# Start of the hybrid layer: the input RMS-norm statistic moved to token rows, first projections and PSUM banks rearranged, closing unread matmuls replaced

A Trainium2 kernel in Tile, reviewed for correctness before it was run.

## The reference

~~~python
import math
import jax, jax.numpy as jnp
from jax import lax
import numpy as np
D_MODEL = 1024
BATCH = 1
SEQ = 256
DEPTH = 1
D_MIX = D_MODEL
N_MIXERS = 4
GROUP_W = D_MIX // N_MIXERS
CONF_KERNEL = 31
CONF_GROUPS = 4
GN_EPS = 1e-5
SCONV_KERNEL = 3
ATT_HEADS = 4
HEAD_DIM = GROUP_W // ATT_HEADS
MOBA_BLOCK = 256
MOBA_TOP_K = 3
Q_BLOCK = 128
LRU_BLOCKS = 4
LRU_BLOCK_W = GROUP_W // LRU_BLOCKS
LRU_CONV = 4
LRU_C = 8.0
D_FF = 4 * D_MODEL
RMS_EPS = 1e-6
CONF_COLS = 2 * GROUP_W
SC_COLS = 3 * GROUP_W
ATT_COLS = 3 * GROUP_W
LRU_COLS = 2 * GROUP_W
IN_COLS = CONF_COLS + SC_COLS + ATT_COLS + LRU_COLS
kernel_name = "hybrid_parallel_groups_moba_rglru_conv"
def rms_norm(x, g):
    xf = x.astype(jnp.float32)
    y = xf * lax.rsqrt(jnp.mean(xf * xf, axis=-1, keepdims=True) + RMS_EPS)
    return (y * g.astype(jnp.float32)).astype(x.dtype)
def causal_depthwise_conv(x, w):
    k_w, c = w.shape
    return lax.conv_general_dilated(
        x, w[:, None, :].astype(x.dtype), window_strides=(1,), padding=[(k_w - 1, 0)],
        dimension_numbers=("NWC", "WIO", "NWC"), feature_group_count=c)
def group_norm_channels(x, g, b):
    bsz, s, c = x.shape
    xf = x.astype(jnp.float32).reshape(bsz, s, CONF_GROUPS, c // CONF_GROUPS)
    mu = jnp.mean(xf, axis=-1, keepdims=True)
    var = jnp.mean(jnp.square(xf - mu), axis=-1, keepdims=True)
    y = ((xf - mu) * lax.rsqrt(var + GN_EPS)).reshape(bsz, s, c)
    return (y * g.astype(jnp.float32) + b.astype(jnp.float32)).astype(x.dtype)
def conformer_conv_mixer(u, dw_w, dw_b, gn_g, gn_b):
    val, gate = jnp.split(u, 2, axis=-1)
    z = val * jax.nn.sigmoid(gate)
    z = causal_depthwise_conv(z, dw_w) + dw_b
    z = group_norm_channels(z, gn_g, gn_b)
    return jax.nn.silu(z)
def short_conv_mixer(u, conv_w):
    b_gate, c_gate, xs = jnp.split(u, 3, axis=-1)
    return b_gate * causal_depthwise_conv(c_gate * xs, conv_w)
def block_diag(x, w, b):
    bsz, s, c = x.shape
    xg = x.reshape(bsz, s, LRU_BLOCKS, LRU_BLOCK_W)
    return jnp.einsum("bsgi,gij->bsgj", xg, w).reshape(bsz, s, c) + b
def rglru_mixer(u, conv_w, conv_b, wa, ba, wx, bx, lam):
    xr, gate = jnp.split(u, 2, axis=-1)
    xc = causal_depthwise_conv(xr, conv_w) + conv_b
    r = jax.nn.sigmoid(block_diag(xc, wa, ba).astype(jnp.float32))
    i = jax.nn.sigmoid(block_diag(xc, wx, bx).astype(jnp.float32))
    log_a = -LRU_C * r * jax.nn.softplus(-lam.astype(jnp.float32))
    a = jnp.exp(log_a)
    mult = jnp.sqrt(-jnp.expm1(2.0 * log_a))
    bterm = mult * (i * xc.astype(jnp.float32))
    def combine(e1, e2):
        a1, b1 = e1
        a2, b2 = e2
        return a1 * a2, a2 * b1 + b2
    _, h = lax.associative_scan(combine, (a, bterm), axis=1)
    return (h * jax.nn.gelu(gate.astype(jnp.float32))).astype(u.dtype)
def moba_attention(u):
    bsz, s, _ = u.shape
    q, k, v = jnp.split(u.astype(jnp.float32), 3, axis=-1)
    q = q.reshape(bsz, s, ATT_HEADS, HEAD_DIM).transpose(0, 2, 1, 3) * (HEAD_DIM ** -0.5)
    k = k.reshape(bsz, s, ATT_HEADS, HEAD_DIM)
    v = v.reshape(bsz, s, ATT_HEADS, HEAD_DIM)
    nb = -(-s // MOBA_BLOCK)
    pad = nb * MOBA_BLOCK - s
    kp = jnp.pad(k, ((0, 0), (0, pad), (0, 0), (0, 0)))
    vp = jnp.pad(v, ((0, 0), (0, pad), (0, 0), (0, 0)))
    kb = kp.reshape(bsz, nb, MOBA_BLOCK, ATT_HEADS, HEAD_DIM).transpose(0, 3, 1, 2, 4)
    vb = vp.reshape(bsz, nb, MOBA_BLOCK, ATT_HEADS, HEAD_DIM).transpose(0, 3, 1, 2, 4)
    slopes = 2.0 ** (-8.0 * jnp.arange(1, ATT_HEADS + 1, dtype=jnp.float32) / ATT_HEADS)
    kmean = jnp.mean(kb, axis=3)
    gate = jnp.einsum("bhsd,bhnd->bhsn", q, kmean)
    q_blk = jnp.arange(s) // MOBA_BLOCK
    past = jnp.arange(nb)[None, :] < q_blk[:, None]
    gate = jnp.where(past, gate, -jnp.inf)
    topk = max(min(MOBA_TOP_K, nb - 1), 1)
    _, idx = lax.top_k(gate, topk)
    nq = s // Q_BLOCK
    q_c = q.reshape(bsz, ATT_HEADS, nq, Q_BLOCK, HEAD_DIM).transpose(0, 2, 1, 3, 4)
    q_c = q_c.reshape(bsz * nq, ATT_HEADS, Q_BLOCK, HEAD_DIM)
    i_c = idx.reshape(bsz, ATT_HEADS, nq, Q_BLOCK, topk).transpose(0, 2, 1, 3, 4)
    i_c = i_c.reshape(bsz * nq, ATT_HEADS, Q_BLOCK, topk)
    b_ids = jnp.repeat(jnp.arange(bsz), nq)
    n_ids = jnp.tile(jnp.arange(nq), bsz)
    hh = jnp.arange(ATT_HEADS)[:, None, None]
    offs = jnp.arange(MOBA_BLOCK)
    def one_block(args):
        qc, ic, b, n = args
        kbb = kb[b]
        vbb = vb[b]
        t = n * Q_BLOCK + jnp.arange(Q_BLOCK)
        own = (n * Q_BLOCK) // MOBA_BLOCK
        k_own = kbb[:, own]
        v_own = vbb[:, own]
        s_pos = own * MOBA_BLOCK + offs
        d_own = (t[:, None] - s_pos[None, :]).astype(jnp.float32)
        s_own = jnp.einsum("hqd,hkd->hqk", qc, k_own) - slopes[:, None, None] * d_own
        s_own = jnp.where(d_own >= 0, s_own, -jnp.inf)
        kg = kbb[hh, ic]
        vg = vbb[hh, ic]
        sel_pos = ic[..., None] * MOBA_BLOCK + offs
        d_sel = (t[None, :, None, None] - sel_pos).astype(jnp.float32)
        s_sel = jnp.einsum("hqd,hqjkd->hqjk", qc, kg) - slopes[:, None, None, None] * d_sel
        s_sel = jnp.where((ic < own)[..., None], s_sel, -jnp.inf)
        scores = jnp.concatenate([s_sel.reshape(ATT_HEADS, Q_BLOCK, topk * MOBA_BLOCK), s_own], axis=-1)
        p = jax.nn.softmax(scores, axis=-1)
        p_sel = p[..., : topk * MOBA_BLOCK].reshape(ATT_HEADS, Q_BLOCK, topk, MOBA_BLOCK)
        p_own = p[..., topk * MOBA_BLOCK:]
        return (jnp.einsum("hqjk,hqjkd->hqd", p_sel, vg)
                + jnp.einsum("hqk,hkd->hqd", p_own, v_own))
    out = lax.map(one_block, (q_c, i_c, b_ids, n_ids))
    out = out.reshape(bsz, nq, ATT_HEADS, Q_BLOCK, HEAD_DIM).transpose(0, 1, 3, 2, 4)
    return out.reshape(bsz, s, GROUP_W).astype(u.dtype)
def setup_inputs(seed: int = 0) -> dict:
    key = jax.random.key(seed)
    ks = jax.random.split(key, 24)
    f32 = jnp.float32
    def nrm(k, shape, scale):
        return jax.random.normal(k, shape, f32) * scale
    def gain(k, shape):
        return 1.0 + 0.05 * jax.random.normal(k, shape, f32)
    u = jax.random.uniform(ks[20], (DEPTH, GROUP_W), f32, 0.9, 0.999)
    base = u ** (1.0 / LRU_C)
    lru_lam = jnp.log(base) - jnp.log1p(-base)
    return {
        "x": jax.random.normal(ks[0], (BATCH, SEQ, D_MODEL), f32),
        "pre_mix_g": gain(ks[1], (DEPTH, D_MODEL)),
        "w_in": nrm(ks[2], (DEPTH, D_MODEL, IN_COLS), D_MODEL ** -0.5),
        "conf_dw_w": nrm(ks[3], (DEPTH, CONF_KERNEL, GROUP_W), CONF_KERNEL ** -0.5),
        "conf_dw_b": nrm(ks[4], (DEPTH, GROUP_W), 0.02),
        "conf_gn_g": gain(ks[5], (DEPTH, GROUP_W)),
        "conf_gn_b": nrm(ks[6], (DEPTH, GROUP_W), 0.02),
        "sconv_w": nrm(ks[7], (DEPTH, SCONV_KERNEL, GROUP_W), SCONV_KERNEL ** -0.5),
        "lru_conv_w": nrm(ks[8], (DEPTH, LRU_CONV, GROUP_W), LRU_CONV ** -0.5),
        "lru_conv_b": nrm(ks[9], (DEPTH, GROUP_W), 0.02),
        "lru_wa": nrm(ks[10], (DEPTH, LRU_BLOCKS, LRU_BLOCK_W, LRU_BLOCK_W), LRU_BLOCK_W ** -0.5),
        "lru_ba": nrm(ks[11], (DEPTH, GROUP_W), 0.02),
        "lru_wx": nrm(ks[12], (DEPTH, LRU_BLOCKS, LRU_BLOCK_W, LRU_BLOCK_W), LRU_BLOCK_W ** -0.5),
        "lru_bx": nrm(ks[13], (DEPTH, GROUP_W), 0.02),
        "lru_lam": lru_lam,
        "w_out": nrm(ks[14], (DEPTH, D_MIX, D_MODEL), D_MIX ** -0.5),
        "post_mix_g": gain(ks[15], (DEPTH, D_MODEL)),
        "pre_mlp_g": gain(ks[16], (DEPTH, D_MODEL)),
        "mlp_w1": nrm(ks[17], (DEPTH, D_MODEL, D_FF), D_MODEL ** -0.5),
        "mlp_w2": nrm(ks[18], (DEPTH, D_FF, D_MODEL), D_FF ** -0.5),
        "post_mlp_g": gain(ks[19], (DEPTH, D_MODEL)),
    }
def reference(x, pre_mix_g, w_in, conf_dw_w, conf_dw_b, conf_gn_g, conf_gn_b, sconv_w,
              lru_conv_w, lru_conv_b, lru_wa, lru_ba, lru_wx, lru_bx, lru_lam, w_out,
              post_mix_g, pre_mlp_g, mlp_w1, mlp_w2, post_mlp_g):
    splits = [CONF_COLS, CONF_COLS + SC_COLS, CONF_COLS + SC_COLS + ATT_COLS]
    for l in range(DEPTH):
        h = rms_norm(x, pre_mix_g[l])
        u = h @ w_in[l]
        u_conf, u_sc, u_att, u_lru = jnp.split(u, splits, axis=-1)
        y_a = conformer_conv_mixer(u_conf, conf_dw_w[l], conf_dw_b[l], conf_gn_g[l], conf_gn_b[l])
        y_b = short_conv_mixer(u_sc, sconv_w[l])
        y_c = moba_attention(u_att)
        y_d = rglru_mixer(u_lru, lru_conv_w[l], lru_conv_b[l], lru_wa[l], lru_ba[l],
                          lru_wx[l], lru_bx[l], lru_lam[l])
        y = jnp.concatenate([y_a, y_b, y_c, y_d], axis=-1) @ w_out[l]
        x = x + rms_norm(y, post_mix_g[l])
        h = rms_norm(x, pre_mlp_g[l])
        m = jnp.square(jax.nn.relu(h @ mlp_w1[l])) @ mlp_w2[l]
        x = x + rms_norm(m, post_mlp_g[l])
    return x
_drawn_inputs = setup_inputs
def setup_inputs(seed=0):
    import zlib
    import numpy as np
    out = dict(_drawn_inputs(seed))
    spreads = {}
    factors = {'conf_dw_b': 3.614, 'conf_gn_b': 7.267, 'lru_ba': 59.076, 'lru_bx': 35.296}
    for name, (base, spread) in spreads.items():
        noise = np.random.default_rng([zlib.crc32(name.encode()), seed]).standard_normal(out[name].shape)
        drawn = base * np.exp(spread * noise) if base else spread * noise
        out[name] = __import__('jax').numpy.asarray(drawn.astype(out[name].dtype))
    for name, factor in factors.items():
        out[name] = (out[name] * factor).astype(out[name].dtype)
    return out
~~~

## The kernel before

This version passed the check below.

~~~python
from collections import deque
from contextlib import ExitStack
import concourse.bass as bass
import concourse.tile as tile
from concourse import mybir
from concourse.masks import make_identity
from concourse._compat import with_exitstack
F32 = mybir.dt.float32
F32R = mybir.dt.float32r
BF16 = mybir.dt.bfloat16
AF = mybir.ActivationFunctionType
ALU = mybir.AluOpType
AX = mybir.AxisListType
PSUM = bass.MemoryType.PSUM
P = 128
S = 256
D = 1024
KT = D // P
NW = 2048
WARM = 12
RMS_EPS = 1e-6
GN_EPS = 1e-5
CK, SK, LK = 31, 3, 4
HEADS = 4
HD = 64
SLOPES = [2.0 ** (-8.0 * (h + 1) / HEADS) for h in range(HEADS)]
C_CW, C_CB, C_GG, C_GB, C_SW = 0, 31, 32, 33, 34
C_LW, C_LB, C_BA, C_BX, C_LAM = 37, 41, 42, 43, 44
NPAR = 45
C_PRE = 2 * NPAR
C_MLP = C_PRE + KT
PCOLS = C_MLP + KT
HEAD = (("x0", "w0"), ("x1", "w1"), ("x2", "x3", "w2"), ("x4", "x5", "w3"), ("x6", "x7", "w4"), ("w5", "w6"), ("w7",))
HOFF = {b: PCOLS + i * S for i, b in enumerate(sum(HEAD, ()))}
HCOLS = PCOLS + 2 * KT * S
class InOrder:
    def __init__(self, tc, engine):
        self.tc, self.engine = tc, engine
    def __getattr__(self, name):
        f = getattr(self.engine, name)
        def issue(*args, **kwargs):
            ins = f(*args, **kwargs)
            return self.tc.keep_in_program_order(ins)
        return issue
@with_exitstack
def hybrid_layer(ctx, tc, x, head, win, wout, w1, w2, gates, rows, out):
    nc = tc.nc
    V, A, G, T, Q = (InOrder(tc, e) for e in (nc.vector, nc.scalar, nc.gpsimd, nc.tensor, nc.sync))
    cst = ctx.enter_context(tc.tile_pool(name="cst", bufs=1))
    wts = ctx.enter_context(tc.tile_pool(name="wts", bufs=4))
    big = ctx.enter_context(tc.tile_pool(name="big", bufs=1))
    few = ctx.enter_context(tc.tile_pool(name="few", bufs=2))
    wk_ctx = tc.tile_pool(name="wk", bufs=1)
    wk = wk_ctx.__enter__()
    pacc = ctx.enter_context(tc.tile_pool(name="pacc", bufs=1, space=PSUM))
    pmm = ctx.enter_context(tc.tile_pool(name="pmm", bufs=2, space=PSUM))
    psm = ctx.enter_context(tc.tile_pool(name="psm", bufs=2, space=PSUM))
    def sm(name):
        return psm.tile([P, 512], F32, tag="sm", name=name)
    def mm(name):
        return pmm.tile([P, 512], F32, tag="mm", name=name)
    seq = [("in", c) for c in (0, 1, 8, 5, 6, 7, 9, 3, 4, 2)]
    seq += [("out", c) for c in (3, 2, 1, 0)]
    seq += [("w1", 0)]
    for c in range(1, 16):
        seq += [("w1", c), ("w2", c - 1)]
    seq += [("w2", 15)]
    src = {"in": win, "out": wout, "w1": w1, "w2": w2}
    raw, hi, lo = {}, {}, {}
    def new_raw(n):
        k = seq[n]
        raw[k] = wts.tile([P, NW], F32, tag="raw", name=f"raw_{k[0]}{k[1]}")
        return raw[k], src[k[0]][k[1]]
    def load(n, parts=1):
        if n < len(seq):
            w, d = new_raw(n)
            for i in range(parts):
                c = slice(i * NW // parts, (i + 1) * NW // parts)
                Q.dma_start(w[:, c], d[:, c])
    def part(i, parts):
        return slice(i * NW // parts, (i + 1) * NW // parts)
    def split_hi(n, i=0, parts=1):
        if n < len(seq):
            k = seq[n]
            if i == 0:
                hi[k] = wts.tile([P, NW], F32R, tag="hi", name=f"hi_{k[0]}{k[1]}")
            c = part(i, parts)
            A.activation(hi[k][:, c], raw[k][:, c], AF.Copy)
    def split_lo(n, i=0, parts=1):
        if n < len(seq):
            k = seq[n]
            if i == 0:
                lo[k] = wts.tile([P, NW], F32R, tag="lo", name=f"lo_{k[0]}{k[1]}", bufs=3)
            c = part(i, parts)
            V.tensor_tensor(lo[k][:, c], raw[k][:, c], hi[k][:, c].bitcast(F32), op=ALU.subtract)
    def split(n, parts=1):
        for i in range(parts):
            split_hi(n, i, parts)
            split_lo(n, i, parts)
    prm = cst.tile([P, PCOLS], F32, name="prm")
    hd = big.tile([P, HCOLS], F32, tag="yy", name="hd")
    xs = [cst.tile([P, D], F32, name=f"x{t}") for t in range(2)]
    gw = wk.tile([P, 4, P], F32, name="gw")
    c = 0
    for blocks in HEAD:
        n = HOFF[blocks[-1]] + S
        Q.dma_start(hd[:, c:n], head[:, c:n])
        c = n
    def hb(b):
        return hd[:, HOFF[b]:HOFF[b] + S]
    def xpair(k):
        a, b = HOFF[f"x{k}"], HOFF[f"x{k + 1}"] - HOFF[f"x{k}"]
        return hd[:, a:a + 2 * b].rearrange("p (k c) -> p k c", c=b)[:, :, :S]
    load(1, 2)
    load(2, 2)
    load(3)
    warm = cst.tile([P, 256], BF16, name="warm")
    G.memset(warm, 0.0)
    pw = mm("warm")
    for _ in range(WARM):
        T.matmul(pw[:, :256], warm[:, :P], warm, start=True, stop=True)
    def pc(t, c, n=1):
        return prm[:, t * NPAR + c:t * NPAR + c + n]
    eps_r = cst.tile([P, 1], F32, name="eps_r")
    G.memset(eps_r, RMS_EPS)
    eps_g = cst.tile([P, 1], F32, name="eps_g")
    G.memset(eps_g, GN_EPS)
    ones = cst.tile([P, 1], F32, name="ones")
    G.memset(ones, 1.0)
    ident = cst.tile([P, P], F32, name="ident")
    G.memset(ident, 1.0)
    G.affine_select(out=ident, in_=ident, pattern=[[-1, P]], compare_op=ALU.is_equal, fill=0.0, base=0,
                    channel_multiplier=1)
    hF = wts.tile([P, KT, S], F32, tag="hi", name="hF")
    hT = big.tile([P, KT, S], F32R, tag="hT", name="hT")
    hL = big.tile([P, KT, S], F32R, tag="hL", name="hL")
    sq = [wk.tile([P, 2, 2, S], F32, name="sq", tag=t) for t in ("sqx", "pTs")]
    sq = [q[:, i] for q in sq for i in range(2)]
    def bank(b, name):
        return mm(name) if b < 0 else pacc.tile([P, 512], F32, tag=f"acc{b}", name=name)
    pu0 = [bank(b, f"pu0_{j}") for j, b in enumerate((-1, 0))]
    def native(k):
        for j in range(2):
            T.matmul(pu0[j][:, :S], hb(f"w{k}")[:, j * P:(j + 1) * P], hF[:, k, :], start=(k == 0), stop=(k == KT - 1))
    lam = hd[:, C_LAM:C_LAM + NPAR + 1:NPAR]
    spn = cst.tile([P, 2], F32, name="spn")
    spp = cst.tile([P, 2], F32, name="spp")
    nl = wk.tile([P, 2], F32, name="nl")
    ab = wk.tile([P, 2], F32, name="ab")
    e = wk.tile([P, 2], F32, name="e")
    sr = wk.tile([P, 2], F32, name="sr")
    s2 = wk.tile([P, 2], F32, name="s2")
    q = wk.tile([P, 2], F32, name="q_")
    A.preload_act_table(AF.Exp)
    def hf(k):
        V.tensor_scalar(hF[:, k, :], hb(f"x{k}"), hd[:, C_PRE + k:C_PRE + k + 1], None, op0=ALU.mult)
    def square(k):
        A.activation(sq[k // 2], xpair(k), AF.Square)
    def add(a, b):
        V.tensor_tensor(a, a, b, op=ALU.add)
    def h_hi(k):
        A.activation(hT[:, k:k + 2, :], hF[:, k:k + 2, :], AF.Copy)
    def h_lo(k):
        V.tensor_tensor(hL[:, k:k + 2, :], hF[:, k:k + 2, :], hT[:, k:k + 2, :].bitcast(F32), op=ALU.subtract)
    hf(0)
    hf(1)
    V.tensor_scalar(nl, lam, -1.0, None, op0=ALU.mult)
    square(0)
    h_hi(0)
    hf(2)
    V.tensor_tensor(ab, nl, lam, op=ALU.max)
    A.activation(e, ab, AF.Exp, scale=-1.0)
    G.tensor_copy(prm, hd[:, :PCOLS])
    hf(3)
    square(2)
    hf(4)
    add(sq[0], sq[1])
    square(4)
    h_hi(2)
    hf(5)
    add(sq[0], sq[2])
    square(6)
    A.preload_act_table(AF.Sqrt)
    hf(6)
    hf(7)
    add(sq[0], sq[3])
    V.tensor_scalar(sr, e, 2.0, None, op0=ALU.add)
    add(sq[0][:, 0], sq[0][:, 1])
    V.reciprocal(sr, sr)
    h_hi(4)
    h_hi(6)
    h_lo(0)
    h_lo(2)
    for k in range(5):
        native(k)
    R1 = cst.tile([P, S], F32, name="R1")
    R2 = cst.tile([P, S], F32, name="R2")
    rstd = cst.tile([P, 2], F32, name="rstd")
    pss = sm("pss")
    for t in range(2):
        T.matmul(pss[:, t:t + 1], sq[0][:, 0, t * P:(t + 1) * P], ones, start=True, stop=True)
    A.activation(rstd, pss[:, 0:2], AF.Sqrt, bias=eps_r, scale=1.0 / D)
    V.reciprocal(rstd, rstd)
    h_lo(4)
    native(5)
    pr = sm("pR")
    for t in range(2):
        T.transpose(pr[:, t * P:(t + 1) * P], rstd[:, t:t + 1].to_broadcast([P, P]), ident)
    native(6)
    native(7)
    zpad = wk.tile([P, 2, CK - 1 + S], F32, name="zpad")
    G.memset(zpad[:, :, :CK - 1], 0.0)
    xpad = wk.tile([P, 2, LK - 1 + S], F32, name="xpad")
    G.memset(xpad[:, :, :LK - 1], 0.0)
    cpad = wk.tile([P, 2, SK - 1 + S], F32, name="cpad")
    G.memset(cpad[:, :, :SK - 1], 0.0)
    identb = cst.tile([P, P], BF16, name="identb")
    G.tensor_copy(identb, ident)
    bones = cst.tile([P, P], F32, name="bones")
    G.memset(bones, 0.0)
    G.memset(bones[0:64, 0:64], 1.0 / 64)
    G.memset(bones[64:128, 64:128], 1.0 / 64)
    bone2 = cst.tile([P, 2], F32, name="bone2")
    G.memset(bone2, 0.0)
    G.memset(bone2[0:64, 0:1], 1.0 / 64)
    G.memset(bone2[64:128, 1:2], 1.0 / 64)
    dist = wk.tile([P, S], F32, name="dist")
    G.iota(dist, pattern=[[1, S]], base=-P, channel_multiplier=-1, allow_small_or_imprecise_dtypes=True)
    G.affine_select(out=dist, in_=dist, pattern=[[-1, S]], compare_op=ALU.is_ge, fill=-1e30, base=P,
                    channel_multiplier=1)
    alibi = wk.tile([P, HEADS, S], BF16, name="alibi")
    vaug = wk.tile([P, 2, HEADS, HD + 1], F32, name="vaug")
    G.memset(vaug[:, :, :, HD:HD + 1], 1.0)
    G.tensor_tensor(sr, sr, e, op=ALU.mult)
    G.tensor_tensor(s2, sr, sr, op=ALU.mult)
    G.tensor_scalar(q, s2, 1.0 / 19, 1.0 / 17, op0=ALU.mult, op1=ALU.add)
    for n in (15, 13, 11, 9, 7, 5, 3, 1):
        G.tensor_tensor(q, q, s2, op=ALU.mult)
        G.tensor_scalar(q, q, 1.0 / n, None, op0=ALU.add)
    G.tensor_tensor(q, q, sr, op=ALU.mult)
    G.tensor_scalar(q, q, 2.0, None, op0=ALU.mult)
    G.tensor_scalar(nl, nl, 0.0, None, op0=ALU.max)
    G.tensor_tensor(q, q, nl, op=ALU.add)
    G.tensor_scalar(spn, q, -8.0, None, op0=ALU.mult)
    G.tensor_scalar(spp, q, 4.0, None, op0=ALU.mult)
    yy = big.tile([P, 2, KT, S], F32R, tag="yy", name="yy")
    yT, yL = yy[:, 0], yy[:, 1]
    st = {}
    def f3(name, bufs=1, tag=None):
        return wk.tile([P, 2, S], F32, name=name, tag=tag or name, bufs=bufs)
    def y_hi_(k, yf):
        A.activation(yT[:, k:k + 2, :], yf, AF.Copy)
    def y_lo_(k, yf):
        V.tensor_tensor(yL[:, k:k + 2, :], yf, yT[:, k:k + 2, :].bitcast(F32), op=ALU.subtract)
    def two(pu):
        return pu.rearrange("p (j t) -> p j t", j=2)
    def proj(n, between=None):
        c = seq[n][1]
        pu = mm(f"pu{c}")
        H, L = hi["in", c], lo["in", c]
        for j in range(2):
            if j and between:
                between()
            o = pu[:, j * S:(j + 1) * S]
            for k in range(KT):
                ws = slice(j * 1024 + k * P, j * 1024 + (k + 1) * P)
                T.matmul(o, H[:, ws], hT[:, k, :], start=(k == 0), stop=False)
                T.matmul(o, H[:, ws], hL[:, k, :], start=False, stop=False)
                T.matmul(o, L[:, ws], hT[:, k, :], start=False, stop=(k == KT - 1))
        return two(pu)
    def proj_v(n):
        c = seq[n][1]
        pu = mm(f"pu{c}")
        H = hi["in", c].rearrange("p (j k n) -> p k j n", j=2, k=KT)
        L = lo["in", c].rearrange("p (j k n) -> p k j n", j=2, k=KT)
        for t in range(2):
            o = pu[:, t * S:(t + 1) * S]
            for k in range(KT):
                a, b = hT[:, k, t * P:(t + 1) * P], hL[:, k, t * P:(t + 1) * P]
                T.matmul(o, a, H[:, k], start=(k == 0), stop=False)
                T.matmul(o, a, L[:, k], start=False, stop=False)
                T.matmul(o, b, H[:, k], start=False, stop=(k == KT - 1))
        return two(pu)
    cacc = f3("cacc")
    taps = [deque((j, t) for j in range(1, CK)) for t in range(2)]
    def tap(j, t):
        V.scalar_tensor_tensor(cacc[:, t, :], zpad[:, t, j:j + S], pc(t, C_CW + j), cacc[:, t, :],
                               op0=ALU.mult, op1=ALU.add)
    def run_taps(n, t=None):
        c = t if t is not None else int(len(taps[1]) > len(taps[0]))
        for _ in range(n):
            c = c if taps[c] else 1 - c
            if taps[c]:
                tap(*taps[c].popleft())
            c = c if t is not None else 1 - c
    def conf_gate(t):
        g = st["cg", t] = wk.tile([P, S], F32, name="cg", tag="la")
        V.tensor_tensor(g, pu[t][0], R1, op=ALU.mult)
        s = st["sig", t] = wk.tile([P, S], F32, name="sig", tag="lt")
        A.activation(s, g, AF.Sigmoid)
    def conf_val(t):
        g = st["cg", t]
        V.tensor_tensor(g, pu[t][1], R1, op=ALU.mult)
        V.tensor_tensor(zpad[:, t, CK - 1:], g, st["sig", t], op=ALU.mult)
        A.activation(cacc[:, t, :], zpad[:, t, 0:S], AF.Identity, scale=pc(t, C_CW), bias=pc(t, C_CB))
    def gn_mean():
        pm = sm("pm")
        for t in range(2):
            T.matmul(pm[:, t * S:(t + 1) * S], bones, cacc[:, t, :], start=True, stop=True)
        zc = st["zc"] = f3("zc", tag="xc")
        V.tensor_tensor(zc, cacc, two(pm), op=ALU.subtract)
        st["zsq"] = f3("zsq", tag="rg")
        A.activation(st["zsq"], zc, AF.Square)
    def gn_var():
        pv = sm("pvar")
        for t in range(2):
            for i in range(2):
                c = (2 * t + i) * 2
                T.matmul(pv[:, c:c + 2], st["zsq"][:, t, i * P:(i + 1) * P], bone2, start=True, stop=True)
        rs = st["rs"] = wk.tile([P, 8], F32, name="rs")
        A.activation(rs, pv[:, 0:8], AF.Sqrt, bias=eps_g)
        V.reciprocal(rs, rs)
        rx = st["rx"] = f3("rx", tag="ig").rearrange("p j t -> p (j t)")
        A.activation(rx.rearrange("p (c n) -> p c n", n=64), rs.unsqueeze(2).to_broadcast([P, 8, 64]), AF.Copy)
        A.preload_act_table(AF.Silu)
    def gn_out():
        pr = sm("prs")
        for c in range(4):
            T.transpose(pr[:, c * P:(c + 1) * P], st["rx"][:, c * P:(c + 1) * P], ident)
        zc = st["zc"]
        y = st["cy"] = f3("yf", bufs=2)
        for t in range(2):
            V.tensor_tensor(zc[:, t, :], zc[:, t, :], pr[:, t * S:(t + 1) * S], op=ALU.mult)
            for o in (yT, y):
                A.activation(o[:, t, :], zc[:, t, :], AF.Silu, scale=pc(t, C_GG), bias=pc(t, C_GB))
        A.preload_act_table(AF.Sqrt)
    def gn_lo():
        y = st["cy"]
        for t in range(2):
            split_lo(13, t, 2)
            V.tensor_tensor(yL[:, t, :], y[:, t, :], yT[:, t, :].bitcast(F32), op=ALU.subtract)
    def scaled(o, pu, r=None):
        V.tensor_tensor(o, pu, (R1 if r is None else r)[:, None, :].to_broadcast([P, 2, S]), op=ALU.mult)
    def lru_conv(pu):
        scaled(xpad[:, :, LK - 1:], pu)
        xc = st["xc"] = f3("xc")
        for t in range(2):
            A.activation(xc[:, t, :], xpad[:, t, 0:S], AF.Identity, scale=pc(t, C_LW), bias=pc(t, C_LB))
    def lru_taps():
        xc = st["xc"]
        for j in range(1, LK):
            for t in range(2):
                V.scalar_tensor_tensor(xc[:, t, :], xpad[:, t, j:j + S], pc(t, C_LW + j), xc[:, t, :],
                                       op0=ALU.mult, op1=ALU.add)
    def lru_gates():
        xc = st["xc"]
        for w, nm, cb in ((0, "rg", C_BA), (1, "ig", C_BX)):
            pg = sm("pg")
            for t in range(2):
                T.matmul(pg[:, t * S:(t + 1) * S], gw[:, 2 * w + t, :], xc[:, t, :], start=True, stop=True)
            g = st[nm] = f3(nm)
            for t in range(2):
                A.activation(g[:, t, :], pg[:, t * S:(t + 1) * S], AF.Sigmoid, bias=pc(t, cb))
    def lru_exp():
        a, th = f3("la"), f3("lt")
        for t in range(2):
            A.activation(a[:, t, :], st["rg"][:, t, :], AF.Exp, scale=spn[:, t:t + 1])
            A.activation(th[:, t, :], st["rg"][:, t, :], AF.Tanh, scale=spp[:, t:t + 1])
        st["la"], st["lt"] = a, th
    def lru_scan():
        a, th, b = st["la"], st["lt"], st["ig"]
        V.scalar_tensor_tensor(th, a, 1.0, th, op0=ALU.add, op1=ALU.mult)
        run_taps(1)
        V.tensor_tensor(b, b, th, op=ALU.mult)
        run_taps(1)
        h = f3("lh", tag="rg")
        for t in range(2):
            V.tensor_tensor_scan(h[:, t, :], a[:, t, :], b[:, t, :], 0.0, op0=ALU.mult, op1=ALU.add)
        run_taps(1)
        st["ly"] = f3("yf", bufs=2)
        V.tensor_tensor(st["ly"], h, st["ge"], op=ALU.mult)
    def evac(name, pu, tag=None, r=None):
        st[name] = f3(name, tag=tag)
        scaled(st[name], pu, r)
    def att_v(pu):
        for t in range(2):
            A.activation(vaug[:, t, :, 0:HD], pu[:, t, :].rearrange("p (h d) -> p h d", h=HEADS), AF.Copy,
                         scale=rstd[:, t:t + 1])
    def att_scores():
        q, k = st["q"], st["k"]
        st["p"] = wk.tile([P, HEADS, 3 * P], F32, name="prob", tag="sqx")
        st["ps"] = []
        for i in range(2):
            n = (i + 1) * P
            ps = [sm("psc") if i == 0 else pacc.tile([P, 512], F32, tag=f"acc{o}", name="psc1") for o in range(2)]
            ps = [x_[:, :2 * n].rearrange("p (h s) -> p h s", s=n) for x_ in ps]
            for j in range(2):
                for o in range(2):
                    rows_ = slice(o * HD, (o + 1) * HD)
                    T.matmul(ps[o][:, j, :], q[rows_, j, i * P:(i + 1) * P], k[rows_, j, 0:n],
                             start=True, stop=False)
                for o in range(2):
                    T.matmul(ps[o][:, j, :], identb, alibi[:, 2 * j + o, S - n:S], start=False, stop=True)
            st["ps"].append(ps)
    def att_softmax():
        p = st["p"]
        mx = wk.tile([P, 8], F32, name="mx")
        mn = wk.tile([P, 8], F32, name="mn")
        for i in range(2):
            ps = st["ps"][i]
            for o in range(2):
                V.tensor_reduce(mx[:, 4 * i + 2 * o:4 * i + 2 * o + 2], ps[o], axis=AX.X, op=ALU.max)
            run_taps(1)
            V.tensor_scalar(mn[:, 4 * i:4 * i + 4], mx[:, 4 * i:4 * i + 4], -0.125, None, op0=ALU.mult)
            for o in range(2):
                for j in range(2):
                    c = 4 * i + 2 * o + j
                    A.activation(p[:, 2 * j + o, (P if i else 0):(3 * P if i else P)], ps[o][:, j, :], AF.Exp,
                                 scale=0.125, bias=mn[:, c:c + 1])
    def att_ptrans():
        p = st["p"]
        pT = st["pT"] = wk.tile([P, 3, HEADS, P], F32, name="pTs", tag="pTs")
        for b in range(3):
            pt = sm("ptp") if b < 2 else bank(2, "ptp2")
            for h in range(HEADS):
                T.transpose(pt[:, h * P:(h + 1) * P], p[:, h, b * P:(b + 1) * P], ident)
            A.activation(pT[:, b], pt.rearrange("p (h q) -> p h q", h=HEADS), AF.Copy)
    def att_pv():
        pT, v = st["pT"], vaug
        ao = st["ao"] = wk.tile([P, 2, HEADS, HD], F32, name="ao")
        rc = wk.tile([P, 2, HEADS, 1], F32, name="rc")
        for i in range(2):
            po = sm("po")[:, 0:HEADS * (HD + 1)].rearrange("p (h d) -> p h d", h=HEADS)
            for h in range(HEADS):
                for b in range(i + 1):
                    T.matmul(po[:, h, :], pT[:, i + b, h, :], v[:, b, h, :], start=(b == 0), stop=(b == i))
            V.reciprocal(rc[:, i], po[:, :, HD:HD + 1])
            for h in range(HEADS):
                A.activation(ao[:, i, h, :], po[:, h, 0:HD], AF.Copy, scale=rc[:, i, h, :])
    def att_out():
        pt = sm("pao")
        for t in range(2):
            for i in range(2):
                T.transpose(pt[:, t * S + i * P:t * S + (i + 1) * P], st["ao"][:, i, 2 * t:2 * t + 2, :], ident)
        y_hi_(4, two(pt))
        run_taps(4)
        y_lo_(4, two(pt))
    def sc_conv(pu):
        V.tensor_tensor(cpad[:, :, SK - 1:], pu, st["sc_c"], op=ALU.mult)
        acc = st["sacc"] = f3("sacc", tag="k")
        for t in range(2):
            A.activation(acc[:, t, :], cpad[:, t, 0:S], AF.Copy, scale=pc(t, C_SW))
        run_taps(3)
        split_lo(11)
        for j in range(1, SK):
            for t in range(2):
                V.scalar_tensor_tensor(acc[:, t, :], cpad[:, t, j:j + S], pc(t, C_SW + j), acc[:, t, :],
                                       op0=ALU.mult, op1=ALU.add)
    gr = []
    def grow(i):
        g = cst.tile([P, D], F32, name=f"grow{i}")
        Q.dma_start(g, rows[i:i + 1, :].to_broadcast([P, D]))
        gr.append(g)
    pu = {}
    load(4)
    split_hi(1, 0, 2)
    A.activation(R1, pr[:, :S], AF.Copy)
    split_lo(1, 0, 2)
    h_lo(6)
    split_hi(1, 1, 2)
    A.preload_act_table(AF.Sigmoid)
    A.activation(R2, R1, AF.Square)
    pu[0] = [p_[:, :S] for p_ in pu0]
    conf_gate(0)
    split_lo(1, 1, 2)
    pu[1] = proj(1)
    pu[1] = [pu[1][:, t] for t in range(2)]
    split_hi(2, 0, 2)
    conf_val(0)
    split_hi(2, 1, 2)
    split_lo(2, 0, 2)
    run_taps(2, 0)
    split_lo(2, 1, 2)
    split_hi(3)
    pu[2] = proj(2)
    conf_gate(1)
    run_taps(1, 0)
    split_lo(3)
    split_hi(4)
    conf_val(1)
    load(5)
    Q.dma_start(gw, gates)
    run_taps(2, 0)
    run_taps(1)
    for h in range(HEADS):
        G.tensor_scalar(alibi[:, h, :], dist, 8.0 * SLOPES[h], None, op0=ALU.mult)
    pu[3] = proj(3)
    load(6)
    lru_conv(pu[2])
    split_lo(4)
    split_hi(5)
    lru_taps()
    pu[4] = proj(4)
    evac("q", pu[3])
    load(7)
    split_lo(5)
    split_hi(6)
    run_taps(10)
    lru_gates()
    pu[5] = proj_v(5)
    evac("k", pu[4])
    split_lo(6)
    load(8)
    load(9)
    load(10)
    V.tensor_tensor(st["ig"], st["ig"], st["xc"], op=ALU.mult)
    run_taps(6)
    split_hi(7)
    att_scores()
    lru_exp()
    split_lo(7)
    run_taps(3)
    pu[6] = proj(6)
    load(11)
    att_v(pu[5])
    split_hi(8)
    split_hi(9)
    att_softmax()
    split_lo(8)
    pu[7] = proj(7)
    A.activation(st["lt"], st["lt"], AF.Sqrt)
    evac("ge", pu[6])
    A.activation(st["ge"], st["ge"], AF.Gelu_apprx_tanh)
    A.preload_act_table(AF.Sqrt)
    att_ptrans()
    run_taps(2)
    lru_scan()
    Q.dma_start(xs[0], x[0:P, :])
    Q.dma_start(xs[1], x[P:, :])
    pu[8] = proj(8)
    split_lo(9)
    evac("sc_c", pu[7], tag="q", r=R2)
    y_hi_(6, st["ly"])
    split_hi(10)
    grow(0)
    y_lo_(6, st["ly"])
    run_taps(1)
    split_lo(10)
    run_taps(6)
    split_hi(11)
    att_pv()
    pu[9] = proj(9)
    load(12)
    sc_conv(pu[8])
    load(13)
    load(14)
    att_out()
    run_taps(8)
    acc = [[pacc.tile([P, 512], F32, tag=f"acc{2 * t + h}", name=f"acc{t}{h}") for h in range(2)] for t in range(2)]
    def half(h):
        return slice(h * 512, (h + 1) * 512)
    def wide(name, c, a_hi, a_lo, t, o, cs, first, last):
        H, L = hi[name, c], lo[name, c]
        for k in range(2):
            a, b = a_hi(k, t), a_lo(k, t)
            w = slice(k * D + cs.start, k * D + cs.stop)
            T.matmul(o, a, H[:, w], start=first and k == 0, stop=False)
            T.matmul(o, a, L[:, w], start=False, stop=False)
            T.matmul(o, b, H[:, w], start=False, stop=last and k == 1)
    def mix(n, t, h):
        c = seq[n][1]
        wide("out", c, lambda k, t: yT[:, 2 * c + k, t * P:(t + 1) * P],
             lambda k, t: yL[:, 2 * c + k, t * P:(t + 1) * P], t, acc[t][h], half(h), n == 10, n == 13)
    def mix4(n):
        for t in range(2):
            for h in range(2):
                mix(n, t, h)
    mix4(10)
    y = f3("yf", bufs=2)
    split_hi(12)
    split_hi(13)
    split_hi(14)
    run_taps(2 * CK)
    scaled(st["sacc"], st["sacc"])
    mix(11, 0, 0)
    mix(11, 0, 1)
    gn_mean()
    V.tensor_tensor(y, pu[9], st["sacc"], op=ALU.mult)
    y_hi_(2, y)
    split_lo(12, 0, 2)
    y_lo_(2, y)
    mix(11, 1, 0)
    gn_var()
    split_lo(12, 1, 2)
    load(15)
    load(16)
    mix(11, 1, 1)
    gn_out()
    gn_lo()
    h2 = big.tile([P, KT, S], F32R, tag="hT", name="h2T")
    h2L = big.tile([P, KT, S], F32R, tag="hL", name="h2L")
    x1 = xs
    q2 = [cst.tile([P, 1], F32, name=f"q2_{t}") for t in range(2)]
    us = [wk.tile([P, D], F32, name=f"u{t}", tag=("sqx", "pTs")[t]) for t in range(2)]
    sss = [few.tile([P, 2], F32, name="ss2") for t in range(2)]
    def row_u(t, h, g, u):
        V.tensor_tensor(u[:, half(h)], acc[t][h], g[:, half(h)], op=ALU.mult)
    def row_sq(t, h, ss):
        scr = few.tile([P, D], BF16, name="scr", bufs=1)
        A.activation(scr[:, :512], acc[t][h], AF.Square, accum_out=ss[:, h:h + 1])
        if h == 0:
            V.tensor_scalar(ss[:, 0:1], ss[:, 0:1], 1.0 / D, RMS_EPS, op0=ALU.mult, op1=ALU.add)
    def row_rstd(ss):
        r = few.tile([P, 1], F32, name="r")
        A.activation(r, ss[:, 1:2], AF.Sqrt, bias=ss[:, 0:1], scale=1.0 / D)
        V.reciprocal(r, r)
        return r
    pth = {}
    def h2_trans(t, h):
        for b in range(4):
            if t and h and b:
                pth[h, b] = bank(b, "ptha")
            elif h == 0:
                pth[h, b] = (mm, sm)[b % 2]("pth")
            elif t:
                pth[h, b] = pth[0, b][:, P:]
            elif b == 0:
                pth[h, b] = bank(1, "pthb")
            else:
                pth[h, b] = pth[h, 0][:, b * P:]
            T.transpose(pth[h, b][:, :P], x1[t][:, (4 * h + b) * P:(4 * h + b + 1) * P], ident)
    def h2_hi(t, h):
        for b in range(4):
            k = 4 * h + b
            A.activation(h2[:, k, t * P:(t + 1) * P], pth[h, b][:, :P], AF.Copy, scale=prm[:, C_MLP + k:C_MLP + k + 1])
    def h2_lo(t, h):
        for b in range(4):
            k = 4 * h + b
            o, i = (slice(None), k, slice(t * P, (t + 1) * P)), pth[h, b][:, :P]
            g = prm[:, C_MLP + k:C_MLP + k + 1]
            V.scalar_tensor_tensor(h2L[o], i, g, h2[o].bitcast(F32), op0=ALU.mult, op1=ALU.subtract)
    def x1_out(t, h, r, parts=1):
        for i in range(parts):
            c = slice(h * 512 + i * 512 // parts, h * 512 + (i + 1) * 512 // parts)
            V.scalar_tensor_tensor(x1[t][:, c], us[t][:, c], r, x1[t][:, c], op0=ALU.mult, op1=ALU.add)
    pz = []
    def up0(t, k, which):
        H, L = hi["w1", 0], lo["w1", 0]
        ws = slice(k * S, (k + 1) * S)
        for i in which:
            T.matmul(pz[0][:, t * S:(t + 1) * S], (h2, h2, h2L)[i][:, k, t * P:(t + 1) * P], (H, L, H)[i][:, ws],
                     start=(k == 0 and i == 0), stop=(k == KT - 1 and i == 2))
    for n in (12, 13):
        for h in range(2):
            mix(n, 0, h)
    split_lo(14, 0, 4)
    split_lo(14, 1, 4)
    for h in range(2):
        row_sq(0, h, sss[0])
        row_u(0, h, gr[0], us[0])
        if h == 0:
            split_lo(14, 2, 4)
    r0 = row_rstd(sss[0])
    x1_out(0, 0, r0)
    x1_out(0, 1, r0)
    mix(12, 1, 0)
    mix(12, 1, 1)
    split_hi(15, 0, 2)
    split_hi(15, 1, 2)
    split_lo(15, 0, 2)
    h2_trans(0, 0)
    h2_trans(0, 1)
    mix(13, 1, 0)
    h2_hi(0, 0)
    h2_lo(0, 0)
    h2_hi(0, 1)
    h2_lo(0, 1)
    row_sq(1, 0, sss[1])
    row_u(1, 0, gr[0], us[1])
    split_lo(14, 3, 4)
    mix(13, 1, 1)
    pz.append(bank(0, "pz"))
    for k in range(6):
        up0(0, k, (0, 1, 2))
    row_sq(1, 1, sss[1])
    r1 = row_rstd(sss[1])
    x1_out(1, 0, r1, 2)
    h2_trans(1, 0)
    for k in range(6, KT):
        up0(0, k, (0, 1, 2))
    row_u(1, 1, gr[0], us[1])
    h2_hi(1, 0)
    x1_out(1, 1, r1, 2)
    h2_lo(1, 0)
    for k in range(KT // 2):
        up0(1, k, (0, 1))
    h2_trans(1, 1)
    h2_hi(1, 1)
    h2_lo(1, 1)
    split_lo(15, 1, 2)
    for k in range(KT // 2):
        up0(1, k, (2,))
    for k in range(KT // 2, KT):
        up0(1, k, (0, 1))
    for k in range(KT // 2, KT):
        up0(1, k, (2,))
    load(17)
    grow(1)
    wk_ctx.__exit__(None, None, None)
    wk = ctx.enter_context(tc.tile_pool(name="wk2", bufs=2))
    mh, ml = {}, {}
    def up(c, between=None):
        pu = mm(f"pm{c}")
        H, L = hi["w1", c], lo["w1", c]
        for j in range(2):
            if j and between:
                between()
            o = pu[:, j * S:(j + 1) * S]
            for k in range(KT):
                ws = slice(k * S + j * P, k * S + (j + 1) * P)
                T.matmul(o, H[:, ws], h2[:, k, :], start=(k == 0), stop=False)
                T.matmul(o, H[:, ws], h2L[:, k, :], start=False, stop=False)
                T.matmul(o, L[:, ws], h2[:, k, :], start=False, stop=(k == KT - 1))
        return pu
    def relu2(pu):
        m = wk.tile([P, 512], F32, name="mr")
        A.activation(m, pu, AF.Relu)
        V.tensor_tensor(m, m, m, op=ALU.mult)
        return m
    def act(c, m):
        mh[c] = wk.tile([P, 512], F32R, name="mh", bufs=3)
        ml[c] = wk.tile([P, 512], F32R, name="ml", bufs=3)
        A.activation(mh[c], m, AF.Copy)
        V.tensor_tensor(ml[c], m, mh[c].bitcast(F32), op=ALU.subtract)
    m0 = relu2(pz[0])
    def act0():
        pt = sm("ptm")
        for f in range(2):
            for t in range(2):
                T.transpose(pt[:, f * S + t * P:f * S + (t + 1) * P], m0[:, t * S + f * P:t * S + (f + 1) * P], ident)
        act(0, pt)
        accs[1, 2] = sm("acd")[:, :256]
    cols = {(t, h): half(h) for t in range(2) for h in range(2)}
    cols[1, 1], cols[1, 2] = slice(512, 768), slice(768, 1024)
    accs = {k: bank(2 * k[0] + k[1], "acd")[:, :v.stop - v.start] for k, v in cols.items() if k != (1, 2)}
    def down(c, t, h):
        wide("w2", c, lambda k, t: mh[c][:, k * S + t * P:k * S + (t + 1) * P],
             lambda k, t: ml[c][:, k * S + t * P:k * S + (t + 1) * P], t, accs[t, h], cols[t, h], c == 0, c == 15)
    for n in range(14, len(seq)):
        name, c = seq[n]
        if name == "w1":
            pm_ = up(c, act0 if c == 1 else None) if c else None
        elif c < 14:
            for t, h in sorted(cols):
                down(c, t, h)
        load(n + 4)
        split(n + 2)
        if pm_ is not None:
            act(c, relu2(pm_))
            pm_ = None
        if n == 14:
            for t in range(2):
                scr = few.tile([P, D], BF16, name="scr", bufs=1)
                ss = few.tile([P, 1], F32, name="ss")
                A.activation(scr, x1[t], AF.Square, accum_out=ss)
                V.tensor_scalar(q2[t], ss, 1.0 / D, RMS_EPS, op0=ALU.mult, op1=ALU.add)
                V.reciprocal(q2[t], q2[t])
    u = [wk.tile([P, D], F32, name="u") for t in range(2)]
    sss = [few.tile([P, 3], F32, name="ss2") for t in range(2)]
    def last_sq(t, h):
        A.activation(scrl[:, :cols[t, h].stop - cols[t, h].start], accs[t, h], AF.Square, scale=q2[t],
                     accum_out=sss[t][:, h:h + 1])
    def last_u(t, h):
        V.scalar_tensor_tensor(u[t][:, cols[t, h]], accs[t, h], q2[t], gr[1][:, cols[t, h]],
                               op0=ALU.mult, op1=ALU.mult)
    def finish(t, pieces):
        n = 1 + t
        r = few.tile([P, 1], F32, name="r")
        A.activation(r, sss[t][:, n:n + 1], AF.Sqrt, bias=sss[t][:, n - 1:n], scale=1.0 / D)
        V.reciprocal(r, r)
        for a, b in pieces:
            c = slice(a, b)
            V.scalar_tensor_tensor(u[t][:, c], u[t][:, c], r, x1[t][:, c], op0=ALU.mult, op1=ALU.add)
            Q.dma_start(out[t * P:(t + 1) * P, c], u[t][:, c])
    def last_sum(t, h):
        if h == 0:
            V.tensor_scalar(sss[t][:, 0:1], sss[t][:, 0:1], 1.0 / D, RMS_EPS, op0=ALU.mult, op1=ALU.add)
        else:
            V.scalar_tensor_tensor(sss[t][:, 1:2], sss[t][:, 1:2], 1.0 / D, sss[t][:, 0:1], op0=ALU.mult, op1=ALU.add)
    scrl = few.tile([P, D], BF16, name="scr", bufs=1)
    for n in (14, 15):
        for h in range(2):
            down(n, 0, h)
    for h in range(2):
        last_sq(0, h)
        if h == 0:
            last_sum(0, 0)
        last_u(0, h)
    finish(0, ((0, 512), (512, 1024)))
    for h in range(3):
        for n in (14, 15):
            down(n, 1, h)
        last_sq(1, h)
        if h < 2:
            last_sum(1, h)
        last_u(1, h)
    finish(1, ((0, 384), (384, 768), (768, 1024)))
    pb = mm("shapes")
    H15 = hi["w2", 15]
    wide_zeros = warm[:, None, :].to_broadcast([P, 2, 256])
    for lhs, rhs, n in ((H15[:, :P], H15[:, 512:1024], 512), (identb, wide_zeros, 512), (H15[:, :P], H15[:, 512:896], 384),
                        (H15[:, :P], H15[:, 512:576], 64)):
        for _ in range(5):
            T.matmul(pb[:, :n] if rhs is not wide_zeros else pb.rearrange("p (a b) -> p a b", a=2), lhs, rhs,
                     start=True, stop=True)
def kernel(**inputs):
    import numpy as np
    import concourse.bacc as bacc
    from concourse.bass_utils import run_bass_kernel_spmd
    a = {k: np.asarray(v) for k, v in inputs.items()}
    con = np.ascontiguousarray
    arrays = {}
    arrays["x"] = con(a["x"][0])
    w = a["w_in"][0].reshape(KT, P, 20, P)
    wi = w.reshape(KT, P, 10, 2, P).transpose(2, 1, 3, 0, 4).reshape(10, P, NW).copy()
    wi[1] = w[:, :, (3, 1)].transpose(1, 2, 0, 3).reshape(P, NW)
    arrays["win"] = wi
    arrays["wout"] = con(a["w_out"][0].reshape(4, 2, P, D).transpose(0, 2, 1, 3).reshape(4, P, NW))
    arrays["w1"] = con(a["mlp_w1"][0].reshape(KT, P, 16, 256).transpose(2, 1, 0, 3).reshape(16, P, NW))
    arrays["w2"] = con(a["mlp_w2"][0].reshape(16, 2, P, D).transpose(0, 2, 1, 3).reshape(16, P, NW))
    per = np.concatenate([a["conf_dw_w"][0], a["conf_dw_b"], a["conf_gn_g"], a["conf_gn_b"], a["sconv_w"][0],
                          a["lru_conv_w"][0], a["lru_conv_b"], a["lru_ba"], a["lru_bx"], a["lru_lam"]], axis=0)
    per = per.T.reshape(2, P, NPAR)
    blocks = {f"x{k}": a["x"][0][:, k * P:(k + 1) * P].T for k in range(KT)}
    blocks |= {f"w{k}": w[k][:, (2, 0)].reshape(P, S) for k in range(KT)}
    arrays["head"] = con(np.concatenate([per[0], per[1], a["pre_mix_g"].reshape(KT, P).T,
                                         a["pre_mlp_g"].reshape(KT, P).T] + [blocks[b] for b in sum(HEAD, ())], axis=1))
    gates = np.zeros((P, 4, P), a["lru_wa"].dtype)
    for w, nm in enumerate(("lru_wa", "lru_wx")):
        for b in range(4):
            r = (b % 2) * 64
            gates[r:r + 64, 2 * w + b // 2, r:r + 64] = a[nm][0, b]
    arrays["gates"] = gates
    arrays["rows"] = con(np.concatenate([a["post_mix_g"], a["post_mlp_g"]], axis=0))
    names = ("x", "head", "win", "wout", "w1", "w2", "gates", "rows")
    arrays = {n: arrays[n] for n in names}
    nc = bacc.Bacc("TRN2", target_bir_lowering=False, num_devices=1)
    args = [nc.dram_tensor(f"in_{n}_dram", v.shape, mybir.dt.from_np(v.dtype), kind="ExternalInput").ap()
            for n, v in arrays.items()]
    out = nc.dram_tensor("out_0_dram", (S, D), F32, kind="ExternalOutput").ap()
    with tile.TileContext(nc) as tc:
        hybrid_layer(tc, *args, out)
    r = run_bass_kernel_spmd(nc, [{f"in_{n}_dram": v for n, v in arrays.items()}], core_ids=[0])
    return r.results[0]["out_0_dram"].reshape(1, S, D)
~~~

## The change

The sum of squares for the first RMS norm is now taken on the Scalar engine from the token-major `xs` tiles with `accum_out`. This replaces squaring the transposed blocks, adding them on the Vector engine and reducing with matmuls. `xs` is therefore loaded early, and the eight `native` steps run without interruption into `acc0` and `acc1`. The second conformer projection runs pass by pass in `proj_passes`, with the transposes that spread `rstd` along rows placed inside it so that TensorE does not wait for the statistic. The unread matmuls at the end take new shapes.

~~~diff
--- before.py
+++ after.py
@@ -111,8 +111,10 @@
     def xpair(k):
         a, b = HOFF[f"x{k}"], HOFF[f"x{k + 1}"] - HOFF[f"x{k}"]
         return hd[:, a:a + 2 * b].rearrange("p (k c) -> p k c", c=b)[:, :, :S]
     load(1, 2)
+    for t in range(2):
+        Q.dma_start(xs[t], x[t * P:(t + 1) * P, :])
     load(2, 2)
     load(3)
     warm = cst.tile([P, 256], BF16, name="warm")
     G.memset(warm, 0.0)
@@ -133,13 +135,11 @@
                     channel_multiplier=1)
     hF = wts.tile([P, KT, S], F32, tag="hi", name="hF")
     hT = big.tile([P, KT, S], F32R, tag="hT", name="hT")
     hL = big.tile([P, KT, S], F32R, tag="hL", name="hL")
-    sq = [wk.tile([P, 2, 2, S], F32, name="sq", tag=t) for t in ("sqx", "pTs")]
-    sq = [q[:, i] for q in sq for i in range(2)]
     def bank(b, name):
         return mm(name) if b < 0 else pacc.tile([P, 512], F32, tag=f"acc{b}", name=name)
-    pu0 = [bank(b, f"pu0_{j}") for j, b in enumerate((-1, 0))]
+    pu0 = [bank(b, f"pu0_{j}") for j, b in enumerate((0, 1))]
     def native(k):
         for j in range(2):
             T.matmul(pu0[j][:, :S], hb(f"w{k}")[:, j * P:(j + 1) * P], hF[:, k, :], start=(k == 0), stop=(k == KT - 1))
     lam = hd[:, C_LAM:C_LAM + NPAR + 1:NPAR]
@@ -153,62 +153,49 @@
     q = wk.tile([P, 2], F32, name="q_")
     A.preload_act_table(AF.Exp)
     def hf(k):
         V.tensor_scalar(hF[:, k, :], hb(f"x{k}"), hd[:, C_PRE + k:C_PRE + k + 1], None, op0=ALU.mult)
-    def square(k):
-        A.activation(sq[k // 2], xpair(k), AF.Square)
-    def add(a, b):
-        V.tensor_tensor(a, a, b, op=ALU.add)
     def h_hi(k):
         A.activation(hT[:, k:k + 2, :], hF[:, k:k + 2, :], AF.Copy)
     def h_lo(k):
         V.tensor_tensor(hL[:, k:k + 2, :], hF[:, k:k + 2, :], hT[:, k:k + 2, :].bitcast(F32), op=ALU.subtract)
     hf(0)
     hf(1)
     V.tensor_scalar(nl, lam, -1.0, None, op0=ALU.mult)
-    square(0)
     h_hi(0)
     hf(2)
     V.tensor_tensor(ab, nl, lam, op=ALU.max)
     A.activation(e, ab, AF.Exp, scale=-1.0)
     G.tensor_copy(prm, hd[:, :PCOLS])
     hf(3)
-    square(2)
-    hf(4)
-    add(sq[0], sq[1])
-    square(4)
+    A.preload_act_table(AF.Sqrt)
     h_hi(2)
-    hf(5)
-    add(sq[0], sq[2])
-    square(6)
-    A.preload_act_table(AF.Sqrt)
-    hf(6)
-    hf(7)
-    add(sq[0], sq[3])
-    V.tensor_scalar(sr, e, 2.0, None, op0=ALU.add)
-    add(sq[0][:, 0], sq[0][:, 1])
-    V.reciprocal(sr, sr)
+    for k in range(4, KT):
+        hf(k)
     h_hi(4)
     h_hi(6)
-    h_lo(0)
-    h_lo(2)
-    for k in range(5):
+    V.tensor_scalar(sr, e, 2.0, None, op0=ALU.add)
+    V.reciprocal(sr, sr)
+    for k in range(KT):
         native(k)
+    for k in range(0, KT, 2):
+        h_lo(k)
     R1 = cst.tile([P, S], F32, name="R1")
     R2 = cst.tile([P, S], F32, name="R2")
     rstd = cst.tile([P, 2], F32, name="rstd")
-    pss = sm("pss")
-    for t in range(2):
-        T.matmul(pss[:, t:t + 1], sq[0][:, 0, t * P:(t + 1) * P], ones, start=True, stop=True)
-    A.activation(rstd, pss[:, 0:2], AF.Sqrt, bias=eps_r, scale=1.0 / D)
-    V.reciprocal(rstd, rstd)
-    h_lo(4)
-    native(5)
-    pr = sm("pR")
-    for t in range(2):
-        T.transpose(pr[:, t * P:(t + 1) * P], rstd[:, t:t + 1].to_broadcast([P, P]), ident)
-    native(6)
-    native(7)
+    def token_rstd():
+        ss0 = few.tile([P, 2], F32, name="ss0", bufs=1)
+        for t in range(2):
+            scr = few.tile([P, D], BF16, name="scr", bufs=1)
+            A.activation(scr, xs[t], AF.Square, accum_out=ss0[:, t:t + 1])
+        A.activation(rstd, ss0, AF.Sqrt, bias=eps_r, scale=1.0 / D)
+        V.reciprocal(rstd, rstd)
+    def row_of_rstd():
+        pr = sm("pR")
+        for t in range(2):
+            T.transpose(pr[:, t * P:(t + 1) * P], rstd[:, t:t + 1].to_broadcast([P, P]), ident)
+        A.activation(R1, pr[:, :S], AF.Copy)
+        A.activation(R2, R1, AF.Square)
     zpad = wk.tile([P, 2, CK - 1 + S], F32, name="zpad")
     G.memset(zpad[:, :, :CK - 1], 0.0)
     xpad = wk.tile([P, 2, LK - 1 + S], F32, name="xpad")
     G.memset(xpad[:, :, :LK - 1], 0.0)
@@ -267,8 +254,21 @@
                 T.matmul(o, H[:, ws], hT[:, k, :], start=(k == 0), stop=False)
                 T.matmul(o, H[:, ws], hL[:, k, :], start=False, stop=False)
                 T.matmul(o, L[:, ws], hT[:, k, :], start=False, stop=(k == KT - 1))
         return two(pu)
+    def proj_passes(n, between):
+        c = seq[n][1]
+        pu = mm(f"pu{c}")
+        H, L = hi["in", c], lo["in", c]
+        for j in range(2):
+            o = pu[:, j * S:(j + 1) * S]
+            for i, (w, h) in enumerate(((H, hT), (H, hL), (L, hT))):
+                for k in range(KT):
+                    ws = slice(j * 1024 + k * P, j * 1024 + (k + 1) * P)
+                    T.matmul(o, w[:, ws], h[:, k, :], start=(i == 0 and k == 0), stop=(i == 2 and k == KT - 1))
+                if j and i == 0:
+                    between()
+        return two(pu)
     def proj_v(n):
         c = seq[n][1]
         pu = mm(f"pu{c}")
         H = hi["in", c].rearrange("p (j k n) -> p k j n", j=2, k=KT)
@@ -462,26 +462,25 @@
         Q.dma_start(g, rows[i:i + 1, :].to_broadcast([P, D]))
         gr.append(g)
     pu = {}
     load(4)
-    split_hi(1, 0, 2)
-    A.activation(R1, pr[:, :S], AF.Copy)
+    split_hi(1, 0, 4)
+    split_hi(1, 1, 4)
+    split_hi(1, 1, 2)
     split_lo(1, 0, 2)
-    h_lo(6)
-    split_hi(1, 1, 2)
+    split_lo(1, 1, 2)
+    token_rstd()
     A.preload_act_table(AF.Sigmoid)
-    A.activation(R2, R1, AF.Square)
+    split_hi(2, 0, 2)
+    split_lo(2, 0, 2)
+    pu[1] = proj_passes(1, row_of_rstd)
+    pu[1] = [pu[1][:, t] for t in range(2)]
     pu[0] = [p_[:, :S] for p_ in pu0]
     conf_gate(0)
-    split_lo(1, 1, 2)
-    pu[1] = proj(1)
-    pu[1] = [pu[1][:, t] for t in range(2)]
-    split_hi(2, 0, 2)
+    split_hi(2, 1, 2)
     conf_val(0)
-    split_hi(2, 1, 2)
-    split_lo(2, 0, 2)
+    split_lo(2, 1, 2)
     run_taps(2, 0)
-    split_lo(2, 1, 2)
     split_hi(3)
     pu[2] = proj(2)
     conf_gate(1)
     run_taps(1, 0)
@@ -534,10 +533,8 @@
     A.preload_act_table(AF.Sqrt)
     att_ptrans()
     run_taps(2)
     lru_scan()
-    Q.dma_start(xs[0], x[0:P, :])
-    Q.dma_start(xs[1], x[P:, :])
     pu[8] = proj(8)
     split_lo(9)
     evac("sc_c", pu[7], tag="q", r=R2)
     y_hi_(6, st["ly"])
@@ -805,15 +802,16 @@
             last_sum(1, h)
         last_u(1, h)
     finish(1, ((0, 384), (384, 768), (768, 1024)))
     pb = mm("shapes")
-    H15 = hi["w2", 15]
-    wide_zeros = warm[:, None, :].to_broadcast([P, 2, 256])
-    for lhs, rhs, n in ((H15[:, :P], H15[:, 512:1024], 512), (identb, wide_zeros, 512), (H15[:, :P], H15[:, 512:896], 384),
-                        (H15[:, :P], H15[:, 512:576], 64)):
-        for _ in range(5):
-            T.matmul(pb[:, :n] if rhs is not wide_zeros else pb.rearrange("p (a b) -> p a b", a=2), lhs, rhs,
-                     start=True, stop=True)
+    H15, L15 = hi["w2", 15], lo["w2", 15]
+    def unread(n, cols):
+        for i in range(n):
+            T.matmul(pb[:, :cols], (H15, L15)[i % 2][:, i * P:(i + 1) * P], H15[:, 1024:1024 + cols], start=True, stop=True)
+    unread(6, 256)
+    T.matmul(pb[:1, :2], warm[:, :1], warm[:, :2], start=True, stop=True)
+    unread(6, 256)
+    unread(6, 512)
 def kernel(**inputs):
     import numpy as np
     import concourse.bacc as bacc
     from concourse.bass_utils import run_bass_kernel_spmd
~~~

## The check

The check is the build for the chip, then a run in the instruction-level simulator with its race detector on. The run must end, and the outputs must be finite and agree with the reference within bounds. The ways it can end:

A. it passes
B. a data race: two accesses to the same memory (SBUF, PSUM or DRAM) that nothing orders, a PSUM bank conflict among them
C. a semaphore race: a wait that different increments can meet, or an increment or clear that is not ordered with a wait and can change what the wait sees
D. deadlock or hang: instructions wait on each other for ever, whether the build finds the cycle, the simulator stops, or the run times out
E. NaN or inf turns up in an output or on the way
F. wrong values: finite, but they differ from the reference by more than the check allows
G. a read of memory that was never written or still holds another tile's data, or an access out of bounds
H. the build refuses the kernel: no space, an operand or instruction that the hardware rules do not allow, or a check of the builder such as low-precision accumulation
I. the chip stops the program with an error

## The review, before the run

**Statistic.** `A.activation(scr, xs[t], AF.Square, accum_out=ss0[:, t:t+1])` sums x² over the 1024 columns of token `t*P+p`. The old `pss[:, t:t+1]` had the same layout, and it also used raw x without the gain. Both columns of `ss0` are written before `A.activation(rstd, ss0, AF.Sqrt, bias=eps_r, scale=1.0 / D)`. The accumulator adds fp32 results (the Trainium skill, "ScalarE activation tables"), so the bf16 `scr` does not round the sum. `row_sq` and the `n == 14` block already use this form without clearing first. `scr` has `bufs=1`, and its second tile waits only for the first Square, on the same engine.

**`xs`.** Two sync DMAs write it right after `load(1, 2)`, and the later pair is deleted. The first reader is `token_rstd`; the next accesses are `h2_trans` and the in-place `x1_out`, far later. There is no second writer in flight.

**PSUM `acc0`/`acc1`.** `native` opens one group in each bank, with `start` at k=0 and `stop` at k=7. They are read by `conf_gate(0)` and `conf_val(0)`. The next tiles of those tags are `psc1` in `att_scores`, issued long after.

**PSUM `mm`, 2 slots.** The order was warm, pu0_0, pu1, pu2; it is now warm, pu1, pu2, pu3. pu2 needs warm's slot, which has no reader. pu3 needs pu1, whose last reader `conf_val(1)` is issued before `proj(3)`. From there on, each tile still waits only for an earlier tile of the tag whose last reader is issued before it.

**PSUM `sm`, 2 slots.** `pss` is gone. pR takes one slot, the first `pg` the other, and the second `pg` waits for the R1 copy, which is issued much earlier.

**`proj_passes`: least trusted.** Each `o` sees 24 matmuls. `start` is set only at i=0, k=0 and `stop` only at i=2, k=7. The j=1 `start` clears the written bits of the whole bank (the Trainium skill, "PSUM"), but the j=0 group is finished by then. `between()` fires once, at j=1 after i=0, while that group is open. Its transposes write pR, another bank, so the partial sum survives. Column offsets `j * 1024 + k * P` equal those in `proj`.

**Engine-order cycle around `between`.** TensorE waits there for `rstd`.
- Scalar reaches the Sqrt after three `split_hi(1, …)` calls and two Squares, which need only DMAs and finished tiles.
- Vector reaches the reciprocal after the `h_lo` calls and both halves of `split_lo(1)`.
- None of these waits for a matmul of `proj_passes`. The R1 copy and `conf_gate(0)` are issued after it. No cycle.

**Weight pieces.** `split_hi(1, 0, 4)`, `(1, 1, 4)` and `(1, 1, 2)` cover 0–512, 512–1024 and 1024–2048. Only the first has i=0, so the tile is made once. Both halves of hi and lo for n=2 precede `proj(2)`.

**`hF`, `hT`, `hL`.** Every `hf(k)` precedes the `h_hi` and `native` that read it, and all `h_lo` calls precede `proj_passes`. `hF` shares tag `hi` with four slots; the fifth tile, `split_hi(4)`, follows every reader of `hF`.

**`hd` and `yy`.** `hd` is read by `hf`, `native`, `lam` and the `prm` copy, all issued before the first write of `yy`.

**Leftover names.** `sq`, `square`, `add` and the outer `pr` have no remaining use. `xpair` and `ones` are merely unused. `sr` is still computed before GpSimd reads it.

**SBUF space.** Tags `sqx` and `pTs` keep their size from `prob` and `pTs` (6144 bytes). The only addition is `ss0`. The sum is about 197 KB of roughly 213 KB usable per partition.

**Closing matmuls.** H15 and L15 are the last tiles of their tags. Stationary slices end at column 768 and moving slices at 1536 of 2048. The outputs fit one bank. `pb[:1, :2]` from `warm[:, :1]` and `warm[:, :2]` has matching shapes. Nothing reads `pb`.

**Numerics.** The products are the same ones in another order, and the fp32 sum of squares is as accurate as before.

Chances: A 93%, B 1%, C 0.5%, D 1.5%, E 0.5%, F 1.5%, G 0.5%, H 1%, I 0.5%.

Forecast: A

## The result

The version passed the check. It also gave the right result on a Trainium2 chip.

## Which parts matter

Each of these was run through the same check:

- the change without its part at lines 538 to 815 (from `Q.dma_start(xs[0], x[0:P, :])`) of the kernel before: passed the check

## Why

The version holds because every moved producer still precedes its consumer in code order, and no bank or slot is opened under a live reader. The run without the part at lines 538 to 815 decides less. It kept the later `Q.dma_start(xs[0], x[0:P, :])` pair and the old closing matmuls, and it passed. So neither deleting the later load nor reshaping the unread matmuls is needed for a correct result. The other hunks were not run separately. What follows for them rests on the code and on the whole version passing.

**The statistic.** `A.activation(scr, xs[t], AF.Square, accum_out=ss0[:, t:t + 1])` gives one sum per token in the column where `pss` had it. Raw x is squared, as before, and `scale=1.0 / D` still makes the mean. The Trainium skill ("ScalarE activation tables") says the accumulator adds fp32 results, so the bf16 `scr` does not round the sum. Squaring `hF`, which carries the gain, would give a different statistic (not run).

**Order of `rstd`, `R1` and the first gate.** `token_rstd()` is issued before `proj_passes(1, row_of_rstd)`. `conf_gate(0)`, which multiplies by `R1`, now follows it. The old order had `conf_gate(0)` before `proj(1)`. Left there, it would read `R1` before the Copy that writes it, a read of unwritten memory (not run).

**TensorE waiting inside the projection.** The two transposes sit in `between()`, after 24 matmuls for j=0 and 8 for j=1. They wait for `rstd`, whose last writer is `V.reciprocal(rstd, rstd)`. Before that, Vector has the `h_lo` calls and both halves of `split_lo(1)`. Scalar has its `split_hi` pieces, two Squares and the Sqrt. None of these reads the result of `proj_passes` or waits for a slot that it holds, so there is no cycle.

**The accumulation group.** In `proj_passes`, `start=(i == 0 and k == 0)` and `stop=(i == 2 and k == KT - 1)` hold one group open over three passes. On a chip, keeping `proj`'s `start=(k == 0)` would restart the sum at each pass and leave only the `L`·`hT` term (not run). A starting matmul clears the written bits of its whole bank on the quadrants it writes, here all four. The j=0 group is already complete when j=1 starts. `pr = sm("pR")` is in another bank, so the transposes leave the open j=1 group alone.

**Banks.** `pacc` has four, `pmm` two and `psm` two: eight in all. `pu0` now uses `acc0` and `acc1`, read by `conf_gate(0)` and `conf_val(0)`. The next tiles of those tags are `psc1`, written much later.

**Slots.** `hF` takes one of four `hi` slots. `split_hi(4)` is the fifth tile of the tag and comes after `native`, `h_hi` and `h_lo`. The pieces `(1, 0, 4)`, `(1, 1, 4)` and `(1, 1, 2)` cover 0–512, 512–1024 and 1024–2048. Omitting the second would leave columns unwritten that the first pass reads (not run).

The evidence does not show the numerical margin or whether the rearrangement saves time.

## On a chip

The simulator pass alone left open whether the chip's own engine timing and accumulator agree with the model, but the stated result answers this for the run that was made: the version also gave the right result on a Trainium2 chip. Speed there is not shown.

## The review in hindsight

The forecast was right. The deciding step was the engine-by-engine trace around `between`: "None of these waits for a matmul of `proj_passes`." It named the new place where TensorE waits in mid-group for `rstd`, and so for Scalar and Vector, listed what stands ahead of the reciprocal, and found nothing that leads back. Together with the count of 24 matmuls per `o` and the note that pR is in another bank, it closed both the hang and the wrong-sum suspicion by code.

The slot counts also hold: `split_hi(4)` is the fifth `hi` tile, and the `mm` order is warm, pu1, pu2, pu3. The SBUF sum of about 197 KB comes out when the tiles are added up, although its terms were not written out.

One point was right for this version but not needed for the pass. "There is no second writer in flight" was given as a reason for `xs`. The run that kept the later DMA pair had a second writer of the same values and passed, so Tile's ordering of that write after the first load and the Squares was enough.

## What to carry to other kernels

When a projection's matmul loop is turned into passes, check that the start flag fires once per output group and that anything inserted in mid-group writes another PSUM bank. When a statistic moves later in an in-order program, list every reader of its result and check that each moved behind it. Where one engine waits in mid-stream, list what stands ahead of the awaited instruction on each producing engine and look for a need that leads back. When a load is made earlier, check its readers, and also what else reads, writes or holds its destination before and after the new place; here, repeating it later with the same data also passed.
